# Scheduling change around the output projection and the first residual norm: square-root table use on the scalar engine, and the place of one weight split on the vector engine

A Trainium2 kernel in raw Bass, reviewed for correctness before it was run.

## The reference

~~~python
import math
import jax, jax.numpy as jnp
from jax import lax
import numpy as np
D_MODEL = 1024
BATCH = 1
SEQ = 512
DEPTH = 1
DEC_BATCH = 8
DEC_SEQ = 4
PAST_LEN = 4096
PAGE_SIZE = 128
H_RET = 4
DK_RET = D_MODEL // H_RET
DV_RET = 2 * DK_RET
D_RET_QK = H_RET * DK_RET
D_RET_V = H_RET * DV_RET
RET_CHUNK = 128
ROPE_BASE = 10000.0
GN_EPS = 1e-5
D_RNN = 1536
RNN_BLOCK = 128
N_RNN_BLOCKS = D_RNN // RNN_BLOCK
CONV_W = 4
LRU_C = 8.0
D_FF = -(-8 * D_MODEL // (3 * 256)) * 256
RMS_EPS = 1e-6
IN_WIDTHS = (D_RET_QK, D_RET_QK, D_RET_V, D_RET_V, D_RNN, D_RNN)
N_IN = sum(IN_WIDTHS)
SPLITS = tuple(int(s) for s in np.cumsum(IN_WIDTHS)[:-1])
kernel_name = "retnet_rglru_parallel_gated_decoder_step"
def rmsnorm(x, w):
    xf = x.astype(jnp.float32)
    y = xf * lax.rsqrt(jnp.mean(xf * xf, axis=-1, keepdims=True) + RMS_EPS)
    return (y * w.astype(jnp.float32)).astype(x.dtype)
def apply_rope(x, pos):
    half = x.shape[-1] // 2
    inv = ROPE_BASE ** (-jnp.arange(half, dtype=jnp.float32) / half)
    ang = pos.astype(jnp.float32)[:, None] * inv[None, :]
    cos = jnp.cos(ang)[None, :, None, :]
    sin = jnp.sin(ang)[None, :, None, :]
    x1, x2 = x[..., :half], x[..., half:]
    return jnp.concatenate([x1 * cos - x2 * sin, x1 * sin + x2 * cos], axis=-1)
def retention_log_gamma():
    return jnp.log(1.0 - 2.0 ** (-5.0 - jnp.arange(H_RET, dtype=jnp.float32)))
def retention_chunk(q, k, v, s, lg):
    C = q.shape[1]
    idx = jnp.arange(C, dtype=jnp.float32)
    diff = idx[:, None] - idx[None, :]
    causal = diff >= 0
    decay = jnp.where(causal[None], jnp.exp(jnp.where(causal, diff, 0.0)[None] * lg[:, None, None]), 0.0)
    scores = jnp.einsum('bihd,bjhd->bhij', q, k) * decay[None]
    intra = jnp.einsum('bhij,bjhe->bihe', scores, v)
    q_dec = jnp.exp((idx + 1.0)[:, None] * lg[None, :])
    cross = jnp.einsum('bihd,bhde->bihe', q, s) * q_dec[None, :, :, None]
    k_dec = jnp.exp((C - 1.0 - idx)[:, None] * lg[None, :])
    s_new = jnp.exp(C * lg)[None, :, None, None] * s + jnp.einsum('bjhd,bjhe->bhde', k * k_dec[None, :, :, None], v)
    return intra + cross, s_new
def retention(q, k, v, s0):
    B, T, H, _ = q.shape
    lg = retention_log_gamma()
    C = RET_CHUNK if T % RET_CHUNK == 0 else T
    n = T // C
    def to_chunks(t):
        return t.reshape(B, n, C, H, t.shape[-1]).swapaxes(0, 1)
    def step(s, qkv):
        qc, kc, vc = qkv
        o, s = retention_chunk(qc, kc, vc, s, lg)
        return s, o
    s_last, o = lax.scan(step, s0, (to_chunks(q), to_chunks(k), to_chunks(v)))
    return o.swapaxes(0, 1).reshape(B, T, H, -1), s_last
def causal_conv(xr, buf, w, b):
    xc = jnp.concatenate([buf, xr], axis=1)
    T = xr.shape[1]
    y = b
    for j in range(CONV_W):
        y = y + xc[:, j:j + T] * w[j]
    return y, xc[:, -(CONV_W - 1):]
def rg_lru(xc, h0, w_a, b_a, w_x, b_x, lru_param):
    B, T, _ = xc.shape
    xb = xc.reshape(B, T, N_RNN_BLOCKS, RNN_BLOCK)
    r = jax.nn.sigmoid(jnp.einsum('btnd,nde->btne', xb, w_a.astype(jnp.float32)).reshape(B, T, D_RNN) + b_a.astype(jnp.float32))
    i = jax.nn.sigmoid(jnp.einsum('btnd,nde->btne', xb, w_x.astype(jnp.float32)).reshape(B, T, D_RNN) + b_x.astype(jnp.float32))
    log_a = -LRU_C * r * jax.nn.softplus(-lru_param.astype(jnp.float32))
    a = jnp.exp(log_a)
    beta = jnp.sqrt(-jnp.expm1(2.0 * log_a))
    bterm = beta * (i * xc)
    bterm = bterm.at[:, 0].add(a[:, 0] * h0)
    def combine(left, right):
        al, bl = left
        ar, br = right
        return al * ar, ar * bl + br
    _, h = lax.associative_scan(combine, (a, bterm), axis=1)
    return h, h[:, -1]
def hybrid_layer(x, c, pos, s_ret, h_rnn, conv_buf, p):
    dt = x.dtype
    f32 = jnp.float32
    B, T, _ = x.shape
    mod = (jax.nn.silu(c) @ p['w_ada'] + p['b_ada'])[:, None, :]
    sh1, sc1, g1, sh2, sc2, g2 = jnp.split(mod, 6, axis=-1)
    h = rmsnorm(x, p['norm_pre_mix']) * (1 + sc1) + sh1
    q, k, v, g, xr, gr = jnp.split(h @ p['w_in'], SPLITS, axis=-1)
    q = apply_rope(q.astype(f32).reshape(B, T, H_RET, DK_RET), pos)
    k = apply_rope(k.astype(f32).reshape(B, T, H_RET, DK_RET), pos) * (DK_RET ** -0.5)
    v = v.astype(f32).reshape(B, T, H_RET, DV_RET)
    o, s_new = retention(q, k, v, s_ret.astype(f32))
    mu = jnp.mean(o, axis=-1, keepdims=True)
    var = jnp.mean(jnp.square(o - mu), axis=-1, keepdims=True)
    o = (o - mu) * lax.rsqrt(var + GN_EPS)
    ret_y = (o.reshape(B, T, D_RET_V) * p['ret_gn_w'].astype(f32) * jax.nn.silu(g.astype(f32))).astype(dt)
    branch_ret = ret_y @ p['w_br_ret']
    xconv, conv_new = causal_conv(xr, conv_buf.astype(dt), p['conv_w'], p['conv_b'])
    hseq, h_last = rg_lru(xconv.astype(f32), h_rnn.astype(f32), p['w_rg_a'], p['b_rg_a'], p['w_rg_x'], p['b_rg_x'], p['lru_param'])
    rnn_y = (hseq * jax.nn.gelu(gr.astype(f32))).astype(dt)
    branch_rnn = rnn_y @ p['w_br_rnn']
    gates = jax.nn.sigmoid((h @ p['w_mgate'] + p['b_mgate']).astype(f32)).astype(dt)
    ga, gb = jnp.split(gates, 2, axis=-1)
    mixed = (ga * branch_ret + gb * branch_rnn) @ p['w_out']
    x = x + g1 * rmsnorm(mixed, p['norm_post_mix'])
    h2 = rmsnorm(x, p['norm_pre_ffn']) * (1 + sc2) + sh2
    fg, fu = jnp.split(h2 @ p['w_ffn_in'], 2, axis=-1)
    ff = (jax.nn.silu(fg) * fu) @ p['w_ffn_out']
    x = x + g2 * rmsnorm(ff, p['norm_post_ffn'])
    return x, s_new, h_last, conv_new
def setup_inputs(seed: int = 0) -> dict:
    key = jax.random.key(seed)
    ks = jax.random.split(key, 32)
    f32 = jnp.float32
    def nrm(k, shape, scale):
        return jax.random.normal(k, shape, f32) * scale
    u = jax.random.uniform(ks[20], (DEPTH, D_RNN), f32, 0.9, 0.999)
    s = u ** (1.0 / LRU_C)
    lru_param = jnp.log(s) - jnp.log1p(-s)
    return {
        'x_prompt': nrm(ks[0], (BATCH, SEQ, D_MODEL), 1.0),
        'x_sample': nrm(ks[1], (DEC_BATCH, DEC_SEQ, D_MODEL), 1.0),
        'state_ret': nrm(ks[2], (DEPTH, DEC_BATCH, H_RET, DK_RET, DV_RET), 0.3),
        'state_rnn_h': nrm(ks[3], (DEPTH, DEC_BATCH, D_RNN), 0.5),
        'state_rnn_conv': nrm(ks[4], (DEPTH, DEC_BATCH, CONV_W - 1, D_RNN), 1.0),
        'c_prompt': nrm(ks[5], (BATCH, D_MODEL), 1.0),
        'c_sample': nrm(ks[6], (DEC_BATCH, D_MODEL), 1.0),
        'w_ada': nrm(ks[7], (DEPTH, D_MODEL, 6 * D_MODEL), D_MODEL ** -0.5),
        'b_ada': nrm(ks[8], (DEPTH, 6 * D_MODEL), 0.02),
        'norm_pre_mix': 1.0 + nrm(ks[9], (DEPTH, D_MODEL), 0.02),
        'norm_post_mix': 1.0 + nrm(ks[10], (DEPTH, D_MODEL), 0.02),
        'norm_pre_ffn': 1.0 + nrm(ks[11], (DEPTH, D_MODEL), 0.02),
        'norm_post_ffn': 1.0 + nrm(ks[12], (DEPTH, D_MODEL), 0.02),
        'w_in': nrm(ks[13], (DEPTH, D_MODEL, N_IN), D_MODEL ** -0.5),
        'ret_gn_w': 1.0 + nrm(ks[14], (DEPTH, D_RET_V), 0.02),
        'w_br_ret': nrm(ks[15], (DEPTH, D_RET_V, D_MODEL), D_RET_V ** -0.5),
        'conv_w': nrm(ks[16], (DEPTH, CONV_W, D_RNN), CONV_W ** -0.5),
        'conv_b': nrm(ks[17], (DEPTH, D_RNN), 0.02),
        'w_rg_a': nrm(ks[18], (DEPTH, N_RNN_BLOCKS, RNN_BLOCK, RNN_BLOCK), RNN_BLOCK ** -0.5),
        'b_rg_a': nrm(ks[19], (DEPTH, D_RNN), 0.02),
        'w_rg_x': nrm(ks[21], (DEPTH, N_RNN_BLOCKS, RNN_BLOCK, RNN_BLOCK), RNN_BLOCK ** -0.5),
        'b_rg_x': nrm(ks[22], (DEPTH, D_RNN), 0.02),
        'lru_param': lru_param,
        'w_br_rnn': nrm(ks[23], (DEPTH, D_RNN, D_MODEL), D_RNN ** -0.5),
        'w_mgate': nrm(ks[24], (DEPTH, D_MODEL, 2 * D_MODEL), D_MODEL ** -0.5),
        'b_mgate': nrm(ks[25], (DEPTH, 2 * D_MODEL), 0.02),
        'w_out': nrm(ks[26], (DEPTH, D_MODEL, D_MODEL), D_MODEL ** -0.5),
        'w_ffn_in': nrm(ks[27], (DEPTH, D_MODEL, 2 * D_FF), D_MODEL ** -0.5),
        'w_ffn_out': nrm(ks[28], (DEPTH, D_FF, D_MODEL), D_FF ** -0.5),
    }
def reference(x_prompt, x_sample, state_ret, state_rnn_h, state_rnn_conv, c_prompt, c_sample,
              w_ada, b_ada, norm_pre_mix, norm_post_mix, norm_pre_ffn, norm_post_ffn,
              w_in, ret_gn_w, w_br_ret, conv_w, conv_b, w_rg_a, b_rg_a, w_rg_x, b_rg_x,
              lru_param, w_br_rnn, w_mgate, b_mgate, w_out, w_ffn_in, w_ffn_out):
    pos_p = jnp.arange(SEQ, dtype=jnp.int32)
    pos_s = PAST_LEN + jnp.arange(DEC_SEQ, dtype=jnp.int32)
    xp, xs = x_prompt, x_sample
    rp, rs, hp, hs, cp, cs = [], [], [], [], [], []
    for l in range(DEPTH):
        p = dict(w_ada=w_ada[l], b_ada=b_ada[l], norm_pre_mix=norm_pre_mix[l], norm_post_mix=norm_post_mix[l],
                 norm_pre_ffn=norm_pre_ffn[l], norm_post_ffn=norm_post_ffn[l], w_in=w_in[l], ret_gn_w=ret_gn_w[l],
                 w_br_ret=w_br_ret[l], conv_w=conv_w[l], conv_b=conv_b[l], w_rg_a=w_rg_a[l], b_rg_a=b_rg_a[l],
                 w_rg_x=w_rg_x[l], b_rg_x=b_rg_x[l], lru_param=lru_param[l], w_br_rnn=w_br_rnn[l],
                 w_mgate=w_mgate[l], b_mgate=b_mgate[l], w_out=w_out[l], w_ffn_in=w_ffn_in[l], w_ffn_out=w_ffn_out[l])
        s0 = jnp.zeros((BATCH, H_RET, DK_RET, DV_RET), jnp.float32)
        h0 = jnp.zeros((BATCH, D_RNN), jnp.float32)
        b0 = jnp.zeros((BATCH, CONV_W - 1, D_RNN), x_prompt.dtype)
        xp, s_p, h_p, c_p = hybrid_layer(xp, c_prompt, pos_p, s0, h0, b0, p)
        xs, s_s, h_s, c_s = hybrid_layer(xs, c_sample, pos_s, state_ret[l], state_rnn_h[l], state_rnn_conv[l], p)
        rp.append(s_p.astype(state_ret.dtype)); rs.append(s_s.astype(state_ret.dtype))
        hp.append(h_p.astype(state_rnn_h.dtype)); hs.append(h_s.astype(state_rnn_h.dtype))
        cp.append(c_p.astype(state_rnn_conv.dtype)); cs.append(c_s.astype(state_rnn_conv.dtype))
    return (xp, xs, jnp.stack(rp), jnp.stack(rs), jnp.stack(hp), jnp.stack(hs), jnp.stack(cp), jnp.stack(cs))
_drawn_inputs = setup_inputs
def setup_inputs(seed=0):
    import zlib
    import numpy as np
    out = dict(_drawn_inputs(seed))
    spreads = {}
    factors = {'norm_pre_mix': 3.263,
     'norm_post_mix': 5.113,
     'norm_pre_ffn': 13.121,
     'norm_post_ffn': 23.748,
     'ret_gn_w': 6.015,
     'b_rg_a': 21.615,
     'b_rg_x': 7.283,
     'b_mgate': 8.0}
    for name, (base, spread) in spreads.items():
        noise = np.random.default_rng([zlib.crc32(name.encode()), seed]).standard_normal(out[name].shape)
        drawn = base * np.exp(spread * noise) if base else spread * noise
        out[name] = __import__('jax').numpy.asarray(drawn.astype(out[name].dtype))
    for name, factor in factors.items():
        out[name] = (out[name] * factor).astype(out[name].dtype)
    return out
~~~

## The kernel before

This version passed the check below.

Parts that the change does not touch are left out, as marked.

~~~python
from contextlib import ExitStack
import math
import numpy as np
import concourse.bass as bass
from concourse import mybir
ALU = mybir.AluOpType
ACT = mybir.ActivationFunctionType
F32 = mybir.dt.float32
F32R = mybir.dt.float32r
P = 128
D = 1024
KD = D // P
SEQ = 512
NB = 8
TS = 4
NS = NB * TS
T = SEQ + NS
HALF = T // 2
NSEQ = 1 + NB
PAST = 4096
H = 4
DK = 256
DV = 512
DR = 1536
NR = DR // P
FF = 2816
NF = FF // P
JT = SEQ // P
ET = DV // P
GN_EPS = 1e-5
RMS_EPS = 1e-6
GELU_C = 2.0 * math.sqrt(2.0 / math.pi)
VEC = {}
# ... lines 34 to 39 left out
NVEC = _at
FIRST_VEC = VEC["n_post"][0]
GROUPS = 4
CON = {}
# ... lines 44 to 48 left out
NCON = _at
FIRST_CON = CON["kdec"][0]
RAW = 2
STATES = 4
ADA_RING = 13
ADA_EARLY = 3
RING = 3
AHEAD = 2
COLS = 1024
ADA_BLOCKS = 6
FIRST_BLOCKS = 2
ADA_COLS = COLS // GROUPS
ROWS = 32
def gamma(h):
    return float(np.float32(1.0) - np.float32(2.0) ** np.float32(-5.0 - h))
class Plan:
# ... lines 65 to 80 left out
    def add_slab(self, key, cols):
        self.slab[key] = len(self.slabs)
        kind = "early" if key[0] in ("fg", "fu") and key[1] < EARLY else "raw"
        mine = self.kinds.setdefault(kind, [])
        self.place.append((kind, len(mine)))
# ... lines 86 to 113 left out
LAST_PARTS = (slice(0, 352), slice(352, T))
HELD = tuple(range(KD - RING, KD))
EARLY = 3
SQUARES = KD + KD + len(HELD) + KD + 1
FO_PARTS = (8, 7, 7)
LAST_TILES = (slice(0, 3), slice(3, 6), slice(6, KD))
FIRST = 4
PAIRS = NF - FIRST
PRODUCTS = 7
BLOCK = KD // 2 * P
# ... lines 124 to 136 left out
NORMALISE_AFTER = [("v", 2), ("v", 3), ("k", 0)]
# ... lines 138 to 142 left out
GATE_TILES = {1: (0,), 4: (1,), 7: (2,), 10: (3,), NR - 1: (4, 5, 6, 7)}
BN_PARTS = (NR // 2, NR // 2)
# ... lines 145 to 157 left out
def make_plan():
# ... lines 159 to 237 left out
    for m in range(KD):
        br_tile(H - 1, m)
    early = [(name, n) for n in range(EARLY) for name in ("fg", "fu")]
    for m in range(KD):
        pl.add_slab(("wo", m, "w", 0), KD * P)
# ... lines 243 to 254 left out
    for half in range(2):
        for n in range(EARLY):
            pl.add_halves([("fg", n, half), ("fu", n, half)])
            for name in ("fg", "fu"):
                pl.step((name, n, "w", 0), (name, n, half))
    for n in range(EARLY, FIRST):
        pl.whole(("fg", n), 1, [KD])
        pl.whole(("fu", n), 1, [KD])
    pl.banks_before = list(pl.uses)
    for m in range(KD - 1):
# ... lines 265 to 275 left out
def slab_source(w, key):
# ... lines 277 to 289 left out
    if kind == "wo":
        return w["w_out"][key[1]]
    if kind in ("fg", "fu"):
        return w["w_fin"][key[1], 0 if kind == "fg" else 1]
    off = sum(FO_PARTS[:key[3]]) * P
    return w["w_fo"][key[1], :, off:off + FO_PARTS[key[3]] * P]
def hybrid_layer_kernel(nc, w, out):
# ... lines 297 to 300 left out
    with ExitStack() as top:
        def sem(name):
            return top.enter_context(nc.semaphore(name))
        def sb(ctx, name, shape, dt=F32):
            return ctx.enter_context(nc.sbuf_tensor(name, shape, dt))
        ps = top.enter_context(nc.psum_tensor("ps", [P, 8, 512], F32))
# ... lines 307 to 319 left out
        gate2 = sb(top, "gate2", [P, KD, NSEQ])
        eps_rms = sb(top, "eps_rms", [P, 1])
        eps_gn = sb(top, "eps_gn", [P, 1])
        c4 = sb(top, "c4", [P, NR])
# ... lines 324 to 402 left out
        xr_ = sb(norm, "x_res", [P, KD, T])
        sqn = sb(norm, "sqn", [P, 2, T])
        rsn = sb(norm, "rsn", [P, T])
        roots_of = sb(norm, "roots_of", [P, 2, (LAST_PARTS[0].stop - LAST_PARTS[0].start) // GROUPS])
# ... lines 407 to 411 left out
        early = ExitStack()
        sb(early, "first_a_hi", [P, EARLY * T])
        early_hi = sb(early, "early_hi", [P, 2 * EARLY, COLS], F32R)
        early_raw0 = sb(early, "early_raw0", [P, 4, COLS])
        sb(early, "first_a_lo", [P, (NF + EARLY) * T - EARLY * T - (2 * EARLY + 4) * COLS])
        early_lo = sb(early, "early_lo", [P, 2 * EARLY, COLS], F32R)
        early_raw1 = sb(early, "early_raw1", [P, 2, COLS])
        early.close()
# ... lines 420 to 432 left out
        raw_in = [sem(f"raw_in{i}") for i in range(RAW)]
        early_in = [sem(f"early_in{i}") for i in range(2 * EARLY)]
        cosin_in, dec_in, xres_in = sem("cosin_in"), sem("dec_in"), sem("xres_in")
        s_loaded = [sem(f"s_loaded{i}") for i in range(STATES)]
# ... lines 437 to 502 left out
        def took_half(key):
            return took(pl.half_tile[key][0])
        last_plain = pl.slab[("fu", FIRST - 1, "w", 0)]
        def place_of(slab):
            return (pl.ringed.index(last_plain) + 1 + slab) % RING
# ... lines 508 to 532 left out
        def product_banks(p):
            if p % 2:
                return 4, 5, 6
            first, second = (2 * (pl.tile[(name, FIRST - 1)] % 2) for name in ("fg", "fu"))
            return first, first + 1, second
        def products_until(p, n):
            return PRODUCTS * p + n
        def a_count(n):
            return 2 * EARLY + max(n - EARLY + 1, 0)
        def cols_of(half):
            return slice(half * HALF, (half + 1) * HALF)
        NORMS = {("post", 0): cols_of(0), ("pre2", 0): cols_of(0), ("post", 1): cols_of(1), ("pre2", 1): cols_of(1),
# ... lines 545 to 621 left out
        def _(sp):
# ... lines 623 to 676 left out
            for h in range(H):
# ... lines 678 to 680 left out
                sp.dma_start(dec[:], w["dec"][h]).then_inc(dec_in, 16)
            load_to(pl.slab[("wo", KD - 2 * EARLY, "w", 0)])
            sp.wait_ge(mix_ready, KD)
            states_stored(sp)
            sp.dma_start(xr_[:], w["x"]).then_inc(xres_in, 16)
            load_to(pl.slab[("fu", EARLY, "w", 0)])
            sp.wait_ge(x1_ready, 2 * KD)
            sp.dma_start(out["y"], xr_[:]).then_inc(x1_stored, 16)
# ... lines 689 to 722 left out
        def _(pe):
# ... lines 724 to 1064 left out
            for half in range(2):
                for n in range(EARLY):
                    both = [(name, n, half) for name in ("fg", "fu")]
                    for key in both:
                        claim_half(key)
                    for k in range(KD):
                        if (half, n, k) == (0, EARLY - 1, 0):
                            add_squares(1, range(0, KD - 2))
                        if (half, n, k) == (0, EARLY - 1, 3):
                            add_squares(1, range(KD - 2, KD))
                        if (half, n, k) == (0, 1, 1):
                            spread_factors(("post", 1))
                        if (half, n, k) == (0, EARLY - 1, 5):
                            spread_factors(("pre2", 1))
                        if n == 0:
                            pe.wait_ge(h_ready, KD * (1 + half) + k + 1)
                        for key in both:
                            mm = half_step(key, k)
                            if k == KD - 1:
                                mm.then_inc(multiplied, 1)
            for n in range(EARLY, FIRST):
                project(("fg", n), [KD], h_hi, h_lo)
                project(("fu", n), [KD], h_hi, h_lo)
            def product(bank, block, name, add=False):
                for k in range(KD // 2):
# ... lines 1090 to 1095 left out
            for p in range(PAIRS):
# ... lines 1097 to 1106 left out
                if p == 0:
                    wait_took(pe, ("fu", FIRST - 1))
                    pe.wait_ge(x_ready, 1)
                pe.wait_ge(blocks_ready, 4 * p + 2)
# ... lines 1111 to 1150 left out
            pe.wait_ge(sq_ready, SQUARES)
            quarter_sums(dst, sqn[:, (KD - 1) % 2, cols], quarter(("post2", 1)), False, True).then_inc(full, 1)
            spread_factors(("post2", 1))
        @block.scalar
        def _(act):
# ... lines 1156 to 1158 left out
            A = nc.scalar.activation
            def split_to(s):
                while nxt[0] <= s and nxt[0] < len(pl.slabs):
                    i = nxt[0]
# ... lines 1163 to 1172 left out
            def ahead(key, part=0):
                split_to(pl.slab[(*key, "w", part)] + AHEAD)
            def evacuate(key, dst, func=ACT.Copy, **kw):
                wait_tile(act, key)
# ... lines 1177 to 1186 left out
            def std(key, half, dst, n, eps):
                wait_full(act, (*key, half))
                b = pl.bank[(*key, half)][0]
                cols = cols_of(half)
                do(A(dst[:, cols], ps[:, b, 0:cols.stop - cols.start], ACT.Sqrt, bias=eps[:, 0:1], scale=1.0 / n),
                   *freed((*key, half)), wait=False)
            def roots_of_part(key):
                wait_full(act, key)
                do(A(quarter_roots(key), ps[:, pl.bank[key][0], 0:quarter(key)], ACT.Sqrt, bias=eps_rms[:, 0:1],
                     scale=1.0 / D), *freed(key), wait=False)
            def square_input(i):
# ... lines 1198 to 1209 left out
            act.wait_ge(eps_ready, 1)
            do(A(halves(rs_in[:]), ps[:, 6:8, 0:HALF], ACT.Sqrt, bias=eps_rms[:, 0:1], scale=1.0 / D), std_ready,
               wait=False)
            for b in range(FIRST_BLOCKS):
                act.wait_ge(block_done, KD * (b + 1))
                do(A(ada_row0[:, b, :], ps[:, (2, 7)[b], 0:ADA_COLS], ACT.Copy), row_ready, wait=False)
                split_to(pl.slab[(("xr", "gr")[b], 0, "w", 0)])
                hi_of_first(b)
            def gates(n):
# ... lines 1219 to 1231 left out
            def roots(tiles):
                for n in tiles:
                    do(A(ee[:, n % 2, :], rr[:, n % 2, :], ACT.Exp, scale=c2n[:, n:n + 1]), e_ready, wait=False)
                for n in tiles:
                    do(A(su[:, n % 2, :], uu[:, n % 2, :], ACT.Sqrt), su_ready, wait=False)
            def modulation_rows(b):
                act.wait_ge(late_used, KD * (b - FIRST_BLOCKS + 1))
# ... lines 1239 to 1272 left out
            for m in range(KD):
                split_to(pl.slab[("bn", m, "w", 1)] + AHEAD)
                if m % 2:
                    modulation_rows(FIRST_BLOCKS + m // 2)
# ... lines 1277 to 1335 left out
                    for d in range(2):
                        if h:
                            act.wait_ge(f_stored[d], 16 * h)
                        turned(("fs", h, d), f_out[:, d, :], spare(("fs", h, d)))
                        wait_freed(act, ("fs", h, d))
                        act.dma_start(out["rp"][h, d * P:(d + 1) * P, :], f_out[:, d, :]).then_inc(f_stored[d], 16)
                elif name == "p3":
                    turned(("os7", h), os_tok, ps[:, 7, :])
                elif name == "mean":
                    gn_squares(h - 1)
            rnn_memory_free(act)
            act.wait_ge(last_saved, NR)
            for h in range(H):
                after = retention_units(h)
                for name, i in head_tiles(h):
                    if name == "br":
                        split_to(pl.slab[("br", h - 1, i // 2, "w")] + AHEAD)
                    else:
                        ahead((name, h, i))
                        evacuate_head(name, h, i)
                    for u in after.get((name, i), ()):
                        unit(h, u)
            for m in range(KD):
                ahead(("ga", m))
                if m == 0:
                    act.wait_ge(v3_ready, ET * H)
                    act.wait_ge(k3_ready, H)
                if m == 6:
                    act.wait_ge(r_ready, ET * H)
                evacuate(("ga", m), gate_a(m), ACT.Sigmoid, bias=vcol("b_ga", m))
                if m == 0:
                    unit(H, "mean")
                if m == 2:
                    unit(H, "var")
            for m in range(KD):
                split_to(pl.slab[("br", H - 1, m // 2, "w")] + AHEAD)
                act.wait_ge(mixed, m + 1)
                do(A(h_hi[:, m, :], acc[:, m, :], ACT.Copy), mix_hi_ready, wait=False)
            def gated(name, m, gate, added):
                t = out_tile((name, m))
                wait_tile(act, (name, m))
                if added:
                    act.wait_ge(sq_added, added)
                do(A(halves(sqn[:, m % 2, :]), t, ACT.Square), sq_ready, wait=False)
                do(A(mo[:, m, 0:HALF], t[:, 0, :], ACT.Copy, scale=gate[:, m, 0:1]), wait=False)
                do(A(mo[:, m, HALF:SEQ], t[:, 1, 0:SEQ - HALF], ACT.Copy, scale=gate[:, m, 0:1]), wait=False)
                do(A(mo[:, m, SEQ:T], t[:, 1, SEQ - HALF:HALF], ACT.Copy), *took((name, m)), wait=False)
            def gated_half(name, m, half, t, gate, added, read):
                wait_tile(act, (name, m, half))
                act.wait_ge(sq_added, added)
                do(A(sqn[:, m % 2, cols_of(half)], t, ACT.Square), sq_ready, wait=False)
                if half == 0:
                    do(A(mo[:, m, 0:HALF], t, ACT.Copy, scale=gate[:, m, 0:1]), *read, wait=False)
                    return
                do(A(mo[:, m, HALF:SEQ], t[:, 0:SEQ - HALF], ACT.Copy, scale=gate[:, m, 0:1]), wait=False)
                do(A(mo[:, m, SEQ:T], t[:, SEQ - HALF:HALF], ACT.Copy), *read, wait=False)
            def held_tile(m, half):
                key = ("wo", m, half)
                pair, side = pl.half_tile[key]
                read = took(pair) if side else (mo_ready, 1) if (m, half) == (KD - 1, 0) else (None, None)
                n = KD - len(HELD)
                added = (m - 2 if m < n + 2 else n) if half == 0 else m - 2 if m < n + 2 else KD - 1
                gated_half("wo", m, half, out_half(key), gate1, added, read)
            def square_of_sum(half, k):
                act.wait_ge(x1_ready, KD * half + k + 1)
                do(A(x1_sq[:, k, :], xr_[:, k, cols_of(half)], ACT.Square), xsq_ready, wait=False)
            def hi_of_second(half, k):
                act.wait_ge(h_scaled, KD * half + k + 1)
                do(A(h_hi[:, k, prompt_of(half)], mo[:, k, prompt_of(half)], ACT.Identity, bias=mod[:, 3 * KD + k, 0:1]),
                   h_hi_ready, wait=False)
            def keep(half):
                at = prompt_of(half)
                for k in range(KD):
                    act.wait_ge(h_ready, KD * (1 + half) + k + 1)
                    do(A(mo[:, k, at], mo[:, k, at], ACT.Identity, bias=mod[:, 3 * KD + k, 0:1]), h_kept, wait=False)
            def silu_half(n, half):
                wait_tile(act, ("fg", n, half))
                if n >= 2:
                    act.wait_ge(a_ready, EARLY * half + n - 1)
                do(A(a_tmp[:, n % 2, cols_of(half)], out_half(("fg", n, half)), ACT.Silu), half_gated, wait=False)
            act.wait_ge(mix_ready, KD)
            states_stored(act)
            for m in range(KD - len(HELD)):
                split_to(pl.slab[("wo", m + 2, "w", 0)])
                gated("wo", m, gate1, max(m - 2, 1) if m >= 2 else 0)
            split_to(pl.slab[("wo", KD - 1, "w", 0)])
            for m in HELD:
                held_tile(m, 0)
            roots_of_part(("post", 0))
            split_to(pl.slab[("fu", EARLY - 1, "w", 0)])
            x1 = iter(range(KD))
            for m, n in zip(HELD, (2, 3, 3)):
                held_tile(m, 1)
                for _ in range(n):
                    square_of_sum(0, next(x1))
            roots_of_part(("pre2", 0))
            roots_of_part(("post", 1))
            for k in range(KD):
                hi_of_second(0, k)
            silu_half(0, 0)
            keep(0)
            for k in range(KD):
                square_of_sum(1, k)
            silu_half(1, 0)
            roots_of_part(("pre2", 1))
            for k in range(KD):
                hi_of_second(1, k)
            silu_half(2, 0)
            def plain_ahead(key):
                split_to(min(pl.slab[(*key, "w", 0)] + AHEAD, last_plain))
            def hi_of_sum(i):
                act.wait_ge(x_summed, i + 1)
                name = ("XC", "XB", "XA", "XD")[i]
                do(A(x_block(None, x_hi, name), x_block(None, mo, name), ACT.Copy), x_hi_ready, wait=False)
            plain_ahead(("fg", EARLY))
            silu_half(0, 1)
            keep(1)
            act.wait_ge(x1_stored, 16)
            hi_of_sum(0)
            hi_of_sum(1)
            silu_half(1, 1)
            hi_of_sum(2)
            hi_of_sum(3)
            silu_half(2, 1)
            def hi_of_blocks(p, slab):
                if p == PAIRS:
                    split_to(last_plain + 1 + slab)
                    return
                u, loaded = p % 2, 16 * (p // 2 + 1)
                if slab == 0:
                    act.wait_ge(a11_in[u], loaded)
                elif slab == 1:
                    act.wait_ge(s1_added[u], loaded)
                    act.wait_ge(s3_added[u], loaded)
                elif slab == 2:
                    act.wait_ge(sums_ready, p + 1)
                else:
                    act.wait_ge(a22_in, 16 * (p + 1))
                if p:
                    act.wait_ge(product_done, products_until(p - 1, 4 + slab))
                elif slab < 3:
                    act.wait_ge(multiplied, pl.slab_end[pl.ringed[pl.ringed.index(last_plain) + 1 + slab - RING]])
                else:
                    act.wait_ge(multiplied, pl.tile_end[("fu", FIRST - 1)])
                do(A(blocks_to(w_hi, h_hi, slab), blocks_from(p, slab), ACT.Copy), blocks_hi, wait=False)
            def copy_part(p, i, product):
                act.wait_ge(product_done, products_until(p, product))
                if p:
                    act.wait_ge(row_made, 3 * (p - 1) + (1, 2, 3, 2)[i])
                q, _, t = product_banks(p)
                do(A(copied(i), ps[:, t if i == 1 else q, 0:HALF], ACT.Copy), part_copied, wait=False)
            def gate_pair(p):
                act.wait_ge(row_made, 3 * p + 3)
                do(A(a_tmp[:, 0, :], a_tmp[:, 0, :], ACT.Silu), half_gated, wait=False)
            def hi_of_gated(p):
                act.wait_ge(pair_gated, p + 1)
                do(A(a_hi[:, FIRST + p, :], a_tmp[:, 0, :], ACT.Copy), a_hi_ready, wait=False)
            for n in range(EARLY, FIRST):
                plain_ahead(("fg", n))
                act.wait_ge(a_ready, EARLY + n - 1 if n >= EARLY + 2 else n + 2)
                evacuate(("fg", n), a_tmp[:, n % 2, :], ACT.Silu)
                plain_ahead(("fu", n))
                if n == FIRST - 1:
                    hi_of_blocks(0, 0)
                    hi_of_blocks(0, 1)
            for p in range(PAIRS):
                if p < 1:
                    hi_of_blocks(p, 2)
                if p:
                    gate_pair(p - 1)
                hi_of_blocks(p, 3)
# ... lines 1507 to 1517 left out
            for m in range(KD - 1):
                ahead(("fo", m), 2)
                gated("fo", m, gate2, KD + max(m - 2, 1) if m >= 2 else 0)
                if m == 0:
                    do(A(sqn[:, 1, 0:1], eps_rms[:, 0:1], ACT.Sqrt), wait=False)
            ahead(("fo", KD - 1), 2)
            last = KD - 1
            for part, cols in enumerate(LAST_PARTS):
                t, end = out_part(part), min(cols.stop, SEQ)
                wait_tile(act, ("fo", last, part))
                act.wait_ge(sq_added, KD + KD - 3)
                do(A(sqn[:, last % 2, cols], t, ACT.Square), sq_ready, wait=False)
                do(A(mo[:, last, cols.start:end], t[:, 0:end - cols.start], ACT.Copy, scale=gate2[:, last, 0:1]),
                   *((None, None) if part else (mo_ready, 2)), wait=False)
# ... lines 1532 to 1536 left out
        def _(dve):
            own = Own(dve, dve_step)
            do = own.done
            V = nc.vector
            nxt = [0]
            def split_to(s):
                while nxt[0] <= s and nxt[0] < len(pl.slabs):
                    i = nxt[0]
# ... lines 1545 to 1550 left out
            def ahead(key, part=0):
                split_to(pl.slab[(*key, "w", part)] + AHEAD)
            def split_x(hi, lo, x, signal):
                do(V.tensor_copy(hi, x))
# ... lines 1555 to 1562 left out
            do(V.memset(c_rows[:], 0.0), rows_clear)
            do(V.memset(eps_rms[:], RMS_EPS))
            do(V.memset(eps_gn[:], GN_EPS), eps_ready)
            dve.wait_ge(sig_c, 1)
# ... lines 1567 to 1587 left out
            def first_input(part):
# ... lines 1589 to 1598 left out
                for k in range(ks.start, ks.stop + 1):
# ... lines 1600 to 1603 left out
                    if part and k == ks.start:
                        split_to(pl.slab[("gr", 0, "w", 0)])
                    if k > ks.start:
                        lo_of_input(0, x_in[:, k - 1, :], k - 1)
            split_to(pl.slab[("xr", 0, "w", 0)])
            first_input(0)
            first_input(1)
# ... lines 1611 to 1663 left out
            for m in range(KD):
                split_to(pl.slab[("bn", m, "w", 1)] + AHEAD)
                wait_took(dve, ("gb", m))
                wait_tile(dve, ("bn", m))
# ... lines 1668 to 1727 left out
            def branch(h, m):
                key = ("br", h, m)
                split_to(pl.slab[("br", h, m // 2, "w")] + AHEAD)
                wait_tile(dve, key)
                if h == 0:
# ... lines 1733 to 1739 left out
            def mix_last(m):
                key = ("br", H - 1, m)
                split_to(pl.slab[("br", H - 1, m // 2, "w")] + AHEAD)
                wait_tile(dve, key)
                ga = gate_a(m)
# ... lines 1745 to 1818 left out
                        if u == "sc":
                            decay_scores(h)
                        elif u == "tk":
                            lo_of_keys(h)
                        elif u[0] == "t" and u != "tvs":
                            lo_of_values(h, int(u[2]))
                        elif u[0] == "b":
                            update_state(h, int(u[1]))
                        elif u == "os":
                            add_tiles(h)
                        elif u == "mean":
                            centre(h - 1)
                    if h and (name, i) == ("v", 1):
                        add_squares(h - 1)
                    if h and (name, i) in NORMALISE_AFTER:
                        normalise(h - 1, NORMALISE_AFTER.index((name, i)))
            for m in range(KD):
                ahead(("ga", m))
                if m == 0:
                    centre(H - 1)
                if m == 1:
                    add_squares(H - 1)
                if 2 <= m <= 4:
                    normalise(H - 1, m - 2)
                for k in {5: (0, 1, 2), 6: (3, 4), 7: (5, 6)}.get(m, ()):
                    mix_before(k)
            for m in range(KD):
                if m == KD - 1:
                    mix_before(m)
                mix_last(m)
                if m:
                    lo_of_mix(m - 1)
            lo_of_mix(KD - 1)
            def add_to_norm(ready, m, cols, signal):
                dve.wait_ge(sq_ready, KD + ready)
                a = sqn[:, 0, cols] if m == 1 else rsn[:, cols]
                do(V.tensor_tensor(rsn[:, cols], a, sqn[:, m % 2, cols], ALU.add), signal)
            whole = slice(0, T)
            items = [(m, whole) for m in range(KD - len(HELD))] + [(m, cols_of(half)) for half in range(2) for m in HELD]
            def add_held(half, m):
                i = items.index((m, cols_of(half)))
                add_to_norm(i + 1, m, cols_of(half), norm_summed if m == KD - 1 else sq_added)
            def one_over(*key):
                wait_freed(dve, key)
                r = quarter_roots(key)
                do(V.reciprocal(r, r), inverted)
            def wait_spread(*key):
                dve.wait_ge(spread, number(key) + 1)
            def add_normed(half, k, signal):
                y, x = (t[:, prompt_of(half)] for t in (mo[:, k, :], xr_[:, k, :]))
                do(V.tensor_tensor(y, y, one_over_of(("post", half), prompt_of(half)), ALU.mult))
                do(V.tensor_tensor(x, x, y, ALU.add), signal, wait=False)
            def over_samples(key):
                return one_over_of(key, slice(SEQ, T)).unsqueeze(1).to_broadcast([P, KD, NS])
            def samples_normed():
                y, x = mo[:, :, SEQ:T], xr_[:, :, SEQ:T]
                do(V.tensor_tensor(y, y, over_samples(("post", 1)), ALU.mult))
                do(V.tensor_tensor(x, x, y, ALU.add))
            def second_input(half, between=None):
                at = prompt_of(half)
                for k in range(KD + 1):
                    if k < KD:
                        do(V.scalar_tensor_tensor(mo[:, k, at], xr_[:, k, at], scale2[:, k, 0:1],
                                                  one_over_of(("pre2", half), at), ALU.mult, ALU.mult), h_scaled,
                           wait=False)
                    if between is not None and k == 1:
                        between()
                    if k:
                        dve.wait_ge(h_hi_ready, KD * (1 + half) + k)
                        do(V.scalar_tensor_tensor(h_lo[:, k - 1, at], mo[:, k - 1, at], mod[:, 3 * KD + k - 1, 0:1],
                                                  h_hi[:, k - 1, at].bitcast(F32), ALU.add, ALU.subtract), h_ready)
            def product_half(n, half):
                key = ("fu", n, half)
                t = a_tmp[:, n % 2, cols_of(half)]
                dve.wait_ge(half_gated, EARLY * half + n + 1)
                wait_tile(dve, key)
                do(V.tensor_tensor(t, t, out_half(key), ALU.mult), *took_half(key))
                split_x(a_hi[:, n, cols_of(half)], a_lo[:, n, cols_of(half)], t, a_ready)
            for m, cols in items[0:KD - len(HELD)]:
                split_to(pl.slab[("wo", m + 2, "w", 0)])
                if m:
                    add_to_norm(m + 1, m, cols, sq_added)
            split_to(pl.slab[("wo", KD - 1, "w", 0)])
            for m in HELD:
                add_held(0, m)
            split_to(pl.slab[("fu", EARLY - 1, "w", 0)])
            dve.wait_ge(xres_in, 16)
            dve.wait_ge(mo_ready, 1)
            one_over("post", 0)
            wait_spread("post", 0)
            x1 = iter(range(KD))
            for m, n in zip(HELD, (4, 2, 2)):
                for _ in range(n):
                    add_normed(0, next(x1), x1_ready)
                add_held(1, m)
            one_over("pre2", 0)
            wait_spread("pre2", 0)
            second_input(0)
            one_over("post", 1)
            wait_took(dve, pl.half_tile[("wo", KD - 1, 1)][0])
            do(V.tensor_tensor(all_samples(mo), all_samples(mo), for_samples(gate1), ALU.mult))
            wait_spread("post", 1)
            samples_normed()
            for k in range(KD):
                add_normed(1, k, x1_ready)
                if k == KD // 2:
                    product_half(0, 0)
            hs2 = mo[:, :, SEQ:T]
            do(V.tensor_tensor(all_samples(mo), all_samples(xr_), for_samples(scale2), ALU.mult))
            product_half(1, 0)
            one_over("pre2", 1)
            wait_spread("pre2", 1)
            def samples_of_second():
                do(V.tensor_tensor(hs2, hs2, over_samples(("pre2", 1)), ALU.mult))
                do(V.tensor_tensor(all_samples(mo), all_samples(mo), for_samples(mod[:, 3 * KD:4 * KD, :]), ALU.add))
                do(V.tensor_copy(h_hi[:, :, SEQ:T], hs2))
                do(V.tensor_tensor(h_lo[:, :, SEQ:T], hs2, h_hi[:, :, SEQ:T].bitcast(F32), ALU.subtract))
            second_input(1, samples_of_second)
            product_half(2, 0)
            def plain_ahead(key):
                split_to(min(pl.slab[(*key, "w", 0)] + AHEAD, last_plain))
            def sums_of_input():
                dve.wait_ge(h_kept, 2 * KD)
                b11, b12 = (x_block(None, mo, name) for name in ("XC", "XB"))
                b21, b22 = (x_block(None, mo, name) for name in ("XD", "XA"))
                do(V.tensor_tensor(b11, b11, b12, ALU.subtract), x_summed)
                do(V.tensor_tensor(b12, b22, b12, ALU.subtract), x_summed)
                do(V.scalar_tensor_tensor(b22, b11, -1.0, b22, ALU.mult, ALU.subtract), x_summed)
                do(V.scalar_tensor_tensor(b21, b22, -1.0, b21, ALU.mult, ALU.subtract), x_summed)
            def lo_of_sum(i):
                name = ("XC", "XB", "XA", "XD")[i]
                dve.wait_ge(x_hi_ready, i + 1)
                do(V.tensor_tensor(x_block(None, x_lo, name), x_block(None, mo, name),
                                   x_block(None, x_hi, name).bitcast(F32), ALU.subtract), x_ready)
            def sums_of_weights(p):
                u, loaded = p % 2, 16 * (p // 2 + 1)
                a11, a12 = raw[:, u, 0:BLOCK], raw[:, u, BLOCK:2 * BLOCK]
                s2, s4 = s24_raw[:, 0, :], s24_raw[:, 1, :]
                dve.wait_ge(a11_in[u], loaded)
                dve.wait_ge(s1_added[u], loaded)
                do(V.tensor_tensor(s2, s13_raw[:, u, 0, :], a11, ALU.add))
                do(V.tensor_tensor(s4, s2, a12, ALU.add), sums_ready)
            def lo_of_blocks(p, slab):
                if p == PAIRS:
                    split_to(last_plain + 1 + slab)
                    return
                dve.wait_ge(blocks_hi, 4 * p + slab + 1)
                do(V.tensor_tensor(blocks_to(w_lo, h_lo, slab), blocks_from(p, slab),
                                   blocks_to(w_hi, h_hi, slab).bitcast(F32), ALU.subtract), blocks_ready)
            gate, up = a_tmp[:, 0, :], a_tmp[:, 1, :]
            def first_row(p, half):
                _, s, t = product_banks(p)
                dve.wait_ge(part_copied, 4 * p + (1, 3)[half])
                dve.wait_ge(product_done, products_until(p, (4, 6)[half]))
                do(V.tensor_tensor(gate[:, cols_of(half)], copied((0, 2)[half]), ps[:, (s, t)[half], 0:HALF], ALU.add),
                   row_made)
            def second_row(p):
                dve.wait_ge(part_copied, 4 * p + 4)
                do(V.tensor_tensor(up[:, cols_of(1)], copied(3), copied(1), ALU.add), row_made)
            def gated_pair(p):
                dve.wait_ge(half_gated, 2 * EARLY + p + 1)
                dve.wait_ge(product_done, products_until(p, 7))
                for half in range(2):
                    g = gate[:, cols_of(half)]
                    u = up[:, cols_of(1)] if half else ps[:, product_banks(p)[0], 0:HALF]
                    do(V.scalar_tensor_tensor(g, u, -1.0, g, ALU.mult, ALU.mult), pair_gated if half else banks_read)
            def lo_of_gated(p):
                dve.wait_ge(a_hi_ready, p + 1)
                do(V.tensor_tensor(a_lo[:, FIRST + p, :], gate, a_hi[:, FIRST + p, :].bitcast(F32), ALU.subtract), a_ready)
            def plain_product(n):
                t = a_tmp[:, n % 2, :]
                wait_took(dve, ("fg", n))
                wait_tile(dve, ("fu", n))
                do(V.tensor_tensor(halves(t), halves(t), out_tile(("fu", n)), ALU.mult), *took(("fu", n)))
            def plain_split(n):
                split_x(a_hi[:, n, :], a_lo[:, n, :], a_tmp[:, n % 2, :], a_ready)
            plain_ahead(("fg", EARLY))
            product_half(0, 1)
            sums_of_input()
            product_half(1, 1)
            lo_of_sum(0)
            lo_of_sum(1)
            product_half(2, 1)
            lo_of_sum(2)
            lo_of_sum(3)
            for n in range(EARLY, FIRST):
                plain_ahead(("fg", n))
                plain_ahead(("fu", n))
                if n < FIRST - 1:
                    plain_product(n)
# ... lines 2009 to 2061 left out
        def _(pool):
            own = Own(pool, pool_step)
            do = own.done
            G = nc.gpsimd
# ... lines 2066 to 2164 left out
def constants():
# ... lines 2166 to 2184 left out
    pos = np.concatenate([np.arange(SEQ), np.tile(PAST + np.arange(TS), NB)]).astype(np.float32)
# ... lines 2186 to 2191 left out
def kernel(**inputs):
# ... lines 2193 to 2236 left out
    for name, a in at.items():
        a = np.ascontiguousarray(a)
        arrays[f"in_{name}"] = a
        ins[name] = nc.dram_tensor(f"in_{name}", a.shape, F32, kind="ExternalInput").ap()
    for name, shape in outs.items():
        dst[name] = nc.dram_tensor(f"out_{name}", shape, F32, kind="ExternalOutput").ap()
# ... lines 2243 to 2252 left out
~~~

## The change

The change shortens the path from the `wo` projection to the second layer input. On the scalar engine, a one-column `Sqrt` is issued after the first `wo` tile, so the table load happens while the tensor engine is still busy rather than in front of `roots_of_part(("post", 0))`. On the vector engine, the split of the remaining early feed-forward slabs moves behind `second_input(0)`. The residual sums and the normalised input are then produced sooner, and the last early weights are still ready before the tensor engine reaches them.

~~~diff
--- before.py
+++ after.py
@@ -1417,8 +1417,10 @@
             states_stored(act)
             for m in range(KD - len(HELD)):
                 split_to(pl.slab[("wo", m + 2, "w", 0)])
                 gated("wo", m, gate1, max(m - 2, 1) if m >= 2 else 0)
+                if m == 0:
+                    do(A(sqn[:, 1, 0:1], eps_rms[:, 0:1], ACT.Sqrt))
             split_to(pl.slab[("wo", KD - 1, "w", 0)])
             for m in HELD:
                 held_tile(m, 0)
             roots_of_part(("post", 0))
@@ -1900,9 +1902,8 @@
                     add_to_norm(m + 1, m, cols, sq_added)
             split_to(pl.slab[("wo", KD - 1, "w", 0)])
             for m in HELD:
                 add_held(0, m)
-            split_to(pl.slab[("fu", EARLY - 1, "w", 0)])
             dve.wait_ge(xres_in, 16)
             dve.wait_ge(mo_ready, 1)
             one_over("post", 0)
             wait_spread("post", 0)
@@ -1913,8 +1914,9 @@
                 add_held(1, m)
             one_over("pre2", 0)
             wait_spread("pre2", 0)
             second_input(0)
+            split_to(pl.slab[("fu", EARLY - 1, "w", 0)])
             one_over("post", 1)
             wait_took(dve, pl.half_tile[("wo", KD - 1, 1)][0])
             do(V.tensor_tensor(all_samples(mo), all_samples(mo), for_samples(gate1), ALU.mult))
             wait_spread("post", 1)
~~~

## The check

The check is the build for the chip, then a run in the instruction-level simulator with its race detector on. The run must end, and the outputs must be finite and agree with the reference within bounds. The ways it can end:

A. it passes
B. a data race: two accesses to the same memory (SBUF, PSUM or DRAM) that nothing orders, a PSUM bank conflict among them
C. a semaphore race: a wait that different increments can meet, or an increment or clear that is not ordered with a wait and can change what the wait sees
D. deadlock or hang: instructions wait on each other for ever, whether the build finds the cycle, the simulator stops, or the run times out
E. NaN or inf turns up in an output or on the way
F. wrong values: finite, but they differ from the reference by more than the check allows
G. a read of memory that was never written or still holds another tile's data, or an access out of bounds
H. the build refuses the kernel: no space, an operand or instruction that the hardware rules do not allow, or a check of the builder such as low-precision accumulation
I. the chip stops the program with an error

## The review, before the run

**Dummy Sqrt on ACT.** `do(A(sqn[:, 1, 0:1], eps_rms[:, 0:1], ACT.Sqrt))` reads `eps_rms`. DVE sets it before `eps_ready`, and ACT waits for that at its start (`act.wait_ge(eps_ready, 1)`).

The written column is slot 1 of `sqn`. Its next writer is the `Square` of `gated("wo", 1)` on the same engine, which overwrites the whole slot. The default `wait` should put the dummy's completion in front of it. The `fo` loop already issues the same instruction with `wait=False`.

DVE first reads slot 1 in `add_to_norm(2, 1, ...)`, behind `sq_ready >= KD + 2`. That count needs the squares of `wo` tiles 0 and 1. The dummy passes no signal to `do`, so `sq_ready`, `sq_added` and `mo_ready` keep their counts.

**Earlier tenant of `sqn` slot 1.** The first write now follows `wait_tile` of `wo` 0 instead of `wo` 1. Both come after `mix_ready >= KD` and `states_stored(act)`. Slot 0 of the same tensor was already written at this point. No remaining reader of older data is visible.

**Which slabs move.** There are 2·EARLY = 6 early slabs. `load_to(("wo", KD - 2 * EARLY))` and the `early` list built before the `wo` loop suggest the order wo2, fg0, wo3, fu0, …, wo7, fu2. In that order `split_to(("wo", KD - 1))` still covers everything up to fg2, and only fu2 is late. If all six came after wo7, all six would be late, which still has to terminate.

**Deadlock.**
- Between the old and new places DVE needs `xres_in`, `mo_ready`, the spreads of post 0 and pre2 0, the held `wo` squares and `h_hi_ready`. None of these is in the early feed-forward loop on PE.
- ACT's `split_to(("fu", EARLY - 1))` is unchanged and precedes `held_tile(m, 1)`, so the hi part does not wait for the moved lo part.
- PE asks for post 1 at (half 0, n 1, k 1). DVE's `one_over("post", 1)` comes after the moved split, which waits for nothing from fg1.
- PE first needs fu2 at n = 2, and its pre2 1 spread is at (0, 2, 5). The split precedes `one_over("pre2", 1)` on DVE, so no cycle forms.
- SP loads fu2 before fg3. The raw ring slots for fg3 and fu3 depend on older `raw` slabs, which are split earlier.
- DVE still splits slabs in the same order through `nxt`, so cumulative lo counts mean the same thing.

**Early buffers still in flight.** This place deserves the least trust. The split now reads `early_raw` and `early_hi` after DVE has signalled `x1_ready` 1..8, `h_scaled` and `h_ready`. Writers gated only by those signals are no longer ordered behind it.

The sizes in words are T = 544, `early_hi` 6144, `early_raw0` 4096, `early_lo` 6144 and `early_raw1` 2048. The padding places `early_hi` at `a_hi` tile 3 and `early_lo` at `a_lo` tile 3. `product_half` writes only tiles 0 to 2, so it is disjoint. Later tiles are written after the split through later semaphores.

`x1_sq` is written by ACT after `x1_ready`, and its allocation is not shown. If it overlapped fu2's raw slot (`early_raw1`, second slab), the move would create a race. Nothing shown puts it there. The `mo`, `h_hi` and `a_tmp` writes go to buffers that are live alongside the early slabs, so they should be disjoint.

**Numerics and legality.** The same arithmetic is done on the same data. `Sqrt` of a positive constant is finite. The ScalarE activation page says a switch of table set costs time only, provided the load is placed, and the compiler places it. No PSUM bank use changes.

Chances: A 0.80, B 0.09, C 0.01, D 0.04, E 0.01, F 0.02, G 0.02, H 0.01, I 0.00.

Forecast: A

## The result

The version passed the check. It also gave the right result on a Trainium2 chip.

## An earlier try

An earlier version of this change failed with a data race:

~~~text
RaceCondition: Single-core race (core 0)
WRITE(sqn) without proper synchronization with prior op WRITE(sqn) which is Activation instruction #450, but this WRITE is only synchronized with Activation instructions through #444.
Prior Instruction I-12655 : ACT Activation out=[dt.float32@sqn_set+544:[[1088, 128], [1, 1]]] in=[dt.float32@eps_rms_set:[[1, 128], [1, 1]], 0, 1, 0] func=ActivationFunctionType.Sqrt  update:S[act_step]++1
Current Instruction I-12662 : ACT Activation wait:S[multiplied]>=138 out=[dt.float32@sqn_set+544:[[1088, 128], [1, 544]]] in=[dt.float32@ps_set+1024:[[4096, 128], [512, 2], [1, 272]], 0, 1, 0] func=ActivationFunctionType.Square  update:S[sq_ready]++1
~~~

From that version to this one:

~~~diff
--- before.py
+++ after.py
@@ -1413,19 +1413,19 @@
                 if n >= 2:
                     act.wait_ge(a_ready, EARLY * half + n - 1)
                 do(A(a_tmp[:, n % 2, cols_of(half)], out_half(("fg", n, half)), ACT.Silu), half_gated, wait=False)
             act.wait_ge(mix_ready, KD)
             states_stored(act)
             for m in range(KD - len(HELD)):
                 split_to(pl.slab[("wo", m + 2, "w", 0)])
                 gated("wo", m, gate1, max(m - 2, 1) if m >= 2 else 0)
                 if m == 0:
-                    do(A(sqn[:, 1, 0:1], eps_rms[:, 0:1], ACT.Sqrt), wait=False)
+                    do(A(sqn[:, 1, 0:1], eps_rms[:, 0:1], ACT.Sqrt))
             split_to(pl.slab[("wo", KD - 1, "w", 0)])
             for m in HELD:
                 held_tile(m, 0)
             roots_of_part(("post", 0))
             split_to(pl.slab[("fu", EARLY - 1, "w", 0)])
             x1 = iter(range(KD))
             for m, n in zip(HELD, (2, 3, 3)):
                 held_tile(m, 1)
                 for _ in range(n):
~~~

## Which parts matter

Each of these was run through the same check:

- the change without its part at lines 1421 to 1421 (from `split_to(pl.slab[("wo", KD - 1, "w", 0)])`) of the kernel before: passed the check
- the change without its part at lines 1904 to 1904 (from `split_to(pl.slab[("fu", EARLY - 1, "w", 0)])`) of the kernel before: passed the check
- the change without its part at lines 1917 to 1917 (from `one_over("post", 1)`) of the kernel before: deadlocked ("DeadlockException: Deadlock detected! / simulate(): machine quiescent with 15 timeline(s) still parked — deadlock: /   core 0 I-12809: parked on SemWait { wait: SyncWait { sync_type: semaphore, id: 152, ant_name: Some("bank_full5"), wait_mode: sem_ge_imm, wait_value: Some(55), wait_reg: None }, receive_overhead_ns: 8 }")

## Why

**The added Sqrt and the next Square.** The dummy is issued at the end of trip `m == 0` and writes `sqn[:, 1, 0:1]`. In trip `m = 1`, `gated` writes `sqn[:, m % 2, :]`, which is the same slot. The race report of the earlier try confirms the overlap. Both writes start at `sqn_set+544`, and T is 544, so this is slot 1. The dummy covers one column and the Square covers 544.

Both instructions run on the scalar engine, yet the detector does not count program order as ordering. It says that the Square is "only synchronized with Activation instructions through #444", while the dummy is #450.

The earlier try differs from this version only in `wait=False` on that one `do`. With the default `wait` the report is gone, so that argument decides the matter. Had the Sqrt landed after the Square, column 0 of the slot would hold about 0.001, the root of `RMS_EPS`, instead of a square. The first token's norm would then be wrong. No run produced that wrong value.

**Readers of slot 1.** The vector engine first takes the new slot 1 in `add_to_norm(2, 1, ...)`, behind `dve.wait_ge(sq_ready, KD + ready)` with `ready` = 2. That needs the Squares of both tiles 0 and 1. The dummy passes no signal to `do`, so it adds nothing to `sq_ready`, and the counts stay as they were. The run without the moved split's deletion keeps the dummy and passed. The older users of slot 1 are partly in lines not shown, and for them the passing runs are the evidence.

**The moved split.** The vector engine's `split_to(pl.slab[("fu", EARLY - 1, "w", 0)])` now stands after `second_input(0)` and before `one_over("post", 1)`. Nothing visible that the vector engine waits for between the old place and the new one depends on that slab. It waits for the residual load, `mo_ready`, the roots and spreads of post 0 and pre2 0, the held squares, and `h_hi_ready`. The scalar engine's own split of the slab stays in place.

The run without the dummy has the moved split and passed. In the run without the deletion, the call stands in both places. The guard `while nxt[0] <= s` should leave the second call nothing to do, and that run passed too.

**Why the split may not vanish.** With the deletion but without the insertion, the run deadlocked. The next split in vector-engine order is then `plain_ahead(("fg", EARLY))`, which comes after `one_over("pre2", 1)` and `product_half(2, 0)`.

A cycle that fits is the following, if `fu` 2 is the slab missing:

- The tensor engine in the early loop at half 0, n = 2 waits for the low part of that slab. It has not reached `add_squares(1, range(KD - 2, KD))`, which it issues at k = 3.
- The scalar engine at `roots_of_part(("pre2", 1))` waits for those sums.
- The vector engine at `one_over("pre2", 1)` waits for those roots. The split that the tensor engine needs lies further on in the vector engine's program.

The parked wait on `bank_full5` suits `wait_full` in the second step. The Square in the race report waits on `multiplied`, so tile waits seem to use another semaphore. The new place comes before `one_over("pre2", 1)`, which breaks this cycle.

**Not settled.** The slab order is not fully shown, so which of the early slabs the moved call covers is inferred. The parked instruction's engine is not printed. Why the `fo` loop's dummy with `wait=False` raises no report is also open, since the lines that `split_to` runs between the two writes are left out. Whether either part saves time was not measured in any run shown.

## On a chip

A simulator pass does not by itself show that the square-root table is active when each Sqrt runs. The Trainium skill's page "ScalarE: Activation LUTs" says that a function missing from the active set gives wrong numbers without an error, and that a compiler pass normally places the load. The version did give the right result on a Trainium2 chip, but nothing shown says whether the early table load saves time.

## The review in hindsight

The forecast was right. The step that decided the first half was "The default `wait` should put the dummy's completion in front of it." The earlier try confirms it, because with `wait=False` the same pair of writes was reported.

A later sentence is true of the code but weak as support: "The `fo` loop already issues the same instruction with `wait=False`." It stands there as reassurance, yet the same form raced in this place. What made the copy in `fo` safe was not checked, and the visible code does not say. The review did rest the order of the two writes on the default `wait`, but it did not say that the form used in `fo` could race here.

For the split, the deciding step was "The split precedes `one_over("pre2", 1)` on DVE, so no cycle forms." The run with the split absent deadlocked, and the scalar engine's wait for the sums of pre2 1, on which that call depends, fits the printed semaphore.

Naming the early buffers as the least trusted place was fair, since their release is partly in lines left out. It proved harmless. The write after write on `sqn` came closer to failing.

## What to carry to other kernels

When an instruction is added only for a side effect such as a table load, find the next write of its scratch output. Ask what orders the two even on one engine, because the race detector does not accept program order between two compute instructions on the scalar engine. A same-looking instruction elsewhere that omits the wait proves nothing about the new place. When a preparation step moves later on one engine, list every wait on that engine between the old place and the new one, and check that none of them depends, directly or through another engine, on the consumer of that step.
